# A change to a kernel

A Trainium2 kernel in Tile for eight cores. Each change is traced through the code before it is run; then its result is given, and at the end why.

## The inputs

From the reference program:

~~~python
D_MODEL = 1024
BATCH = 1
SEQ = 256
DEPTH = 2
CTX_LEN = 256
GRID_W = 64
N_MOD = 9
D_FF = 2816
NORM_EPS = 1e-6
RWKV_HEAD = 64
D_RWKV = 3 * D_MODEL // 4
RWKV_HEADS = D_RWKV // RWKV_HEAD
DECAY_RANK = 64
ICLR_RANK = 64
GATE_RANK = 128
DECAY_SCALE = 0.606531
GN_EPS = 64e-5
D_FOURIER = D_MODEL // 4
FOURIER_GROUPS = 4
FOURIER_GROUP = D_FOURIER // FOURIER_GROUPS
D_A_IN = 3 * D_RWKV + DECAY_RANK + ICLR_RANK + GATE_RANK
D_EVEN_IN = D_A_IN + D_FOURIER
D_MIX_EVEN = D_RWKV + D_FOURIER
D_CONV = 3 * D_MODEL // 4
CONV_WIDTH = 31
POOL_WIDTHS = (2, 4, 8, 16)
D_POOL = D_MODEL // 4
POOL_GROUP = D_POOL // len(POOL_WIDTHS)
D_ODD_IN = 2 * D_CONV + D_POOL
D_MIX_ODD = D_CONV + D_POOL
kernel_name = 'hybrid_rwkv7_fnet_conformer_pool_dit'
~~~

The reference program's inputs, by name, type and shape, before any split over the cores:

~~~text
x: bfloat16 [1, 256, 1024]
c: bfloat16 [1, 1024]
ctx: bfloat16 [1, 256, 1024]
c_ctx: bfloat16 [1024]
ada_w: bfloat16 [2, 1024, 9216]
ada_b: bfloat16 [2, 9216]
norm_g: bfloat16 [2, 3, 1024]
ffn1_w_gu: bfloat16 [2, 1024, 5632]
ffn1_w_down: bfloat16 [2, 2816, 1024]
ffn2_w_gu: bfloat16 [2, 1024, 5632]
ffn2_w_down: bfloat16 [2, 2816, 1024]
e_w_in: bfloat16 [1, 1024, 2816]
e_mu: bfloat16 [1, 2560]
e_w0: bfloat16 [1, 2, 768]
e_w_up: bfloat16 [1, 2, 64, 768]
e_a0: bfloat16 [1, 2, 768]
e_a_up: bfloat16 [1, 2, 64, 768]
e_g_up: bfloat16 [1, 128, 768]
e_k_k: bfloat16 [1, 768]
e_k_a: bfloat16 [1, 768]
e_r_k: bfloat16 [1, 768]
e_gn_w: bfloat16 [1, 768]
e_gn_b: bfloat16 [1, 768]
e_w_out: bfloat16 [1, 1024, 1024]
o_w_in: bfloat16 [1, 1024, 1792]
o_conv_w: bfloat16 [1, 31, 768]
o_conv_b: bfloat16 [1, 768]
o_cnorm_g: bfloat16 [1, 768]
o_pool_w: bfloat16 [1, 4, 64, 64]
o_pool_scale: bfloat16 [1, 256]
o_w_out: bfloat16 [1, 1024, 1024]
final_g: bfloat16 [1024]
~~~

## The kernel

This version passes the check below. Parts that the changes do not touch are left out, as marked.

~~~python
import numpy as np
import ml_dtypes
import concourse.bass as bass
from concourse import mybir
AX = ("core_a", "core_b", "hbm")
G8 = [list(range(8))]
BF = mybir.dt.bfloat16
F32 = mybir.dt.float32
U16 = mybir.dt.uint16
ALU = mybir.AluOpType
ACT = mybir.ActivationFunctionType
MUL, ADD, SUB, MAX = ALU.mult, ALU.add, ALU.subtract, ALU.max
def input_shard_spec():
    return {
        "x": (None, None, AX),
        "ctx": (None, None, AX),
        "norm_g": (None, None, AX),
        "final_g": (AX,),
        "ffn1_w_down": (None, AX, None),
        "ffn2_w_down": (None, AX, None),
        "o_conv_b": (None, AX),
        "o_conv_w": (None, None, AX),
# ... lines 23 to 28 left out
    same = (s // 64) == (t // 64)
    cols, off = [], {}
    def put(name, a):
        off[name] = sum(c.shape[1] for c in cols)
        cols.append(np.asarray(a, np.float32).reshape(128, -1))
# ... lines 34 to 52 left out
    cc, sc = np.cos(ang) / 128.0, -np.sin(ang) / 128.0
    put("fc", np.concatenate([np.block([[cc, z], [z, cc]]), np.block([[sc, z], [z, sc]])], 1))
    n = np.arange(256)
    at = 2 * np.pi * np.outer(n, n) / 256.0
    for tt in range(2):
# ... lines 58 to 60 left out
def _pool_table():
    out = np.zeros((4, 128, 512), np.float32)
    n = 256
    for gi, w in enumerate((2, 4, 8, 16)):
        m = np.zeros((n, n))
        for t in range(n):
            lo, hi = max(t - w // 2, 0), min(t + (w - 1 - w // 2), n - 1)
            m[lo:hi + 1, t] += 1.0 / (hi - lo + 1)
            m[t, t] -= 1.0
        out[gi] = m.reshape(2, 128, n).transpose(1, 0, 2).reshape(128, 512)
    return out.astype(ml_dtypes.bfloat16)
def _core_table():
    out = np.zeros((8, 128, 2), np.float32)
    out[:6, :, 0] = 1.0
    out[6:, :, 1] = 1.0
    return out
def kernel(tc, ins, outs):
    nc = tc.nc
    V, S, PE, GP = nc.vector, nc.scalar, nc.tensor, nc.gpsimd
# ... lines 80 to 83 left out
    with tc.tile_pool(name="sb", bufs=1) as sb, \
            tc.tile_pool(name="wk", bufs=2) as wk, \
            tc.tile_pool(name="pm", bufs=4, space=bass.MemoryType.PSUM) as pm, \
            tc.tile_pool(name="px", bufs=3, space=bass.MemoryType.PSUM) as px:
        cnt = [0]
        cur = [sb]
        GLOBAL = {"ada", "gu", "dn", "ag262", "ag132", "ag256", "a2a256", "a2a128", "snd256", "snd128", "g", "sg", "u", "act256", "act128", "rb", "dg", "sq", "bb",
                  "h0", "h1", "red", "rs", "pay262", "pay132", "hl", "gb", "xt"}
        slp = [None]
        LATE = {"gg", "bon", "b1", "bg", "gw", "fab", "sgt", "sgb", "yn", "yn2"}
        def T(shape, dt=BF, name="t"):
            cnt[0] += 1
            return cur[0].tile(shape, dt, name="%s_%d" % (name, cnt[0]))
        def W(shape, dt=BF, tag="w", bufs=2, pool=None):
            cnt[0] += 1
            if pool is not None:
                return pool.tile(shape, dt, name="%s_%d" % (tag, cnt[0]), tag=tag, bufs=bufs)
            pool = wk if tag in GLOBAL else slp[0] if tag in LATE else cur[0]
            return pool.tile(shape, dt, name="%s_%d" % (tag, cnt[0]), tag=tag, bufs=bufs)
        def MM():
            cnt[0] += 1
            return pm.tile([128, 512], F32, name="mm_%d" % cnt[0], tag="mm")
        def AU():
            cnt[0] += 1
            return px.tile([128, 512], F32, name="au_%d" % cnt[0], tag="au")
        pid = nc.sync.partition_id()
        hc = pid % 6
        last = {}
        def D(out, in_, after=None):
            i = nc.sync.dma_start(out=out, in_=in_)
            for a in ([] if after is None else [after]):
                tc.add_manual_dep(i.ins, a.ins.name,
                                  mybir.DependencyInfo(mybir.DependencyClass.Sync, mybir.DependencyReason.DATA),
                                  reason="bulk load behind an exchange")
            return i
        cst = T([128, carr.shape[1]], BF, "cst")
        def C(name, n=128):
            return cst[:, coff[name]:coff[name] + n]
# ... lines 122 to 124 left out
        zt = T([128, 128], BF, "zt")
        warmth = T([128, 1], F32, "warmth")
        S.dma_start(out=c8[:, 0, :], in_=ins["c"][0, :].rearrange("(p k) -> p k", p=128))
        S.dma_start(out=c8[:, 1, :], in_=ins["c_ctx"][:].rearrange("(p k) -> p k", p=128))
        S.dma_start(out=cst[:, 0:256], in_=cdram[:, 0:256])
# ... lines 130 to 134 left out
        def warm(n):
            ps = AU()
            for _ in range(n):
                PE.matmul(ps[:], lhsT=zt[:], rhs=zt[:].unsqueeze(1).to_broadcast([128, 4, 128]), start=True, stop=True)
        NV = 80
# ... lines 140 to 142 left out
        def vec(eng, name, src, n=1, p0=0, p1=128, after=None):
            vcol[name] = nv[0]
            i = eng.dma_start(out=vb[p0:p1, nv[0]:nv[0] + n], in_=src, allow_slow_non_contiguous=True)
            if after is not None:
                tc.add_manual_dep(i.ins, after.ins.name,
                                  mybir.DependencyInfo(mybir.DependencyClass.Sync, mybir.DependencyReason.DATA),
                                  reason="small load behind an exchange")
            nv[0] += n
        def col(ap):
            return ap.unsqueeze(1)
        def vv(name, i=0):
            return vf[:, vcol[name] + i:vcol[name] + i + 1]
# ... lines 155 to 157 left out
        def load_ada(l, js, after=None):
            for j in js:
                ada[l, j] = W([128, 8, 128], BF, "ada", 5)
                D(ada[l, j][:], ins["ada_w"][l, :, bass.ds(j * 1024 + pid * 128, 128)].rearrange("(p k) c -> p k c", p=128), after)
# ... lines 162 to 165 left out
        S.dma_start(out=vr[0:18, :], in_=ins["ada_b"].rearrange("l (j c) -> (l j) c", c=1024)[:, bass.ds(pid_a * 128, 128)])
        S.dma_start(out=vr[18:24, :], in_=ins["norm_g"].rearrange("l n p -> (l n) p"))
        D(xt[0][:], ins["x"][0].rearrange("(q p) c -> p q c", p=128))
        def load_gu(name, l, after=None, w=None, qs=(0, 1)):
            if w is None:
                w = W([128, 8, 704], BF, "gu", 2)
            for q in qs:
                D(w[:, :, q * 352:(q + 1) * 352],
                  ins[name][l, :, bass.ds(q * 2816 + pid * 352, 352)].rearrange("(k p) c -> p k c", p=128), after)
            return w
        def load_dn(name, l, after=None):
            w = W([128, 3, 1024], BF, "dn", 2)
            D(w[:, 0:2, :], ins[name][l, 0:256, :].rearrange("(k p) c -> p k c", p=128), after)
            D(w[0:96, 2, :], ins[name][l, 256:352, :], after)
            return w
# ... lines 181 to 187 left out
        mx = tc.alloc_tile_pool(name="mx", bufs=1)
        ewp = tc.alloc_tile_pool(name="ewp", bufs=1)
        ew = ewp.tile([128, 8, 768], BF, name="ew")
        wuw = mx.tile([128, 2, 128], BF, name="wuw")
        wua = mx.tile([128, 2, 128], BF, name="wua")
        gup = mx.tile([128, 128], BF, name="gup")
        ewo = mx.tile([128, 8, 128], BF, name="ewo")
        xww = mx.tile([128, 2, 256], BF, name="xww")
# ... lines 196 to 199 left out
        def load_ew(i, o, after=None):
            D(ew[:, :, 128 * i:128 * (i + 1)], ewin[:, bass.ds(o, 128)].rearrange("(k p) c -> p k c", p=128), after)
        def loads_b(after):
            D(cst[:, 256:], cdram[:, 256:], after)
            load_ada(0, (4, 3), after)
            D(ew[:, :, 384:640], ewin[:, 2304:2560].rearrange("(k p) c -> p k c", p=128), after)
            load_ew(1, hc * 128 + 768, after)
            load_ew(2, hc * 128 + 1536, after)
        def loads_vec(after):
            mu0 = ins["e_mu"][0]
            Q = nc.sync
            vec(Q, "mu_r", mu0[0:2304].rearrange("(j c) -> c j", j=3)[bass.ds(hc * 128, 128), :], 3, after=after)
            vec(Q, "mu_wg", mu0[2304:2560].rearrange("(j p) -> p j", p=128), 2, after=after)
            vec(Q, "a0", ins["e_a0"][0].rearrange("d c -> c d")[bass.ds(hc * 128, 128), :], 2, after=after)
            for nm in ("e_k_k", "e_k_a", "e_r_k", "e_gn_w", "e_gn_b"):
                vec(Q, nm, col(ins[nm][0][bass.ds(hc * 128, 128)]), after=after)
            for d in range(2):
                D(wuw[0:64, d, :], ins["e_w_up"][0, d, :, bass.ds(hc * 128, 128)], after)
                D(wuw[64:65, d, :], ins["e_w0"][0, d:d + 1, bass.ds(hc * 128, 128)], after)
                D(wua[64:128, d, :], ins["e_a_up"][0, d, :, bass.ds(hc * 128, 128)], after)
        def loads_c(after):
            load_ew(0, hc * 128, after)
            D(gup[:], ins["e_g_up"][0, :, bass.ds(hc * 128, 128)], after)
            load_ew(5, 2560 + (pid % 2) * 128, after)
            D(cm[:], mdram[bass.ds(pid, 1), :, :].rearrange("o p c -> p (o c)"), after)
            Q = nc.sync
            vec(Q, "final_g", col(ins["final_g"][:]), after=after)
            vec(Q, "cb", col(ins["o_conv_b"][0]), 1, 0, 96, after=after)
            vec(Q, "cg", col(ins["o_cnorm_g"][0]), 1, 0, 96, after=after)
            vec(Q, "ps", col(ins["o_pool_scale"][0]), 1, 96, 128, after=after)
            vec(Q, "cw", ins["o_conv_w"][0].rearrange("w c -> c w"), 31, 0, 96, after=after)
        cm = T([128, 2], F32, "cm")
        hm = T([128, 2], F32, "hm")
# ... lines 233 to 239 left out
        def order(inst, after):
            tc.add_manual_dep(inst.ins, after.ins.name,
                              mybir.DependencyInfo(mybir.DependencyClass.NoSync, mybir.DependencyReason.DATA),
                              reason="issue order")
        def do_mod(l, j, after=None):
            ps = AU()
            for k in range(8):
                m = PE.matmul(ps[:, 0:2], lhsT=ada[l, j][:, k, :], rhs=csil[:, k, :], start=(k == 0), stop=(k == 7))
                if after is not None:
                    order(m, after)
            V.tensor_scalar(mod[:, l, j, :], ps[:, 0:2], vv("ab%d" % l, j), None, op0=ADD)
            if j % 3 == 1:
                V.tensor_scalar(gsc[:, l, j // 3, :], mod[:, l, j, :], 1.0, vv("ng", 3 * l + j // 3), op0=ADD, op1=MUL)
            if j % 3 == 2:
                V.tensor_scalar(gate[:, l, j // 3, :], mod[:, l, j, :], 0.5 if j != 5 else 1.0, None, op0=MUL)
        ps = AU()
# ... lines 256 to 266 left out
        NT = {0: 256, 1: 256, 2: 128, 3: 128}
        hcur = {}
        pays = {}
        def hv(s):
            return hcur[s] if s > 0 else h[0][:]
        def stats(src, dst, np_=128, eps=1024e-6 / 8):
            sq = W([128, 256], BF, "sq")
            nt = src.shape[-1]
            if np_ < 128:
                V.memset(sq[:], 0.0)
            S.activation(sq[0:np_, 0:nt], src, ACT.Square)
            ps = AU()
            nq = nt // 128
            for q in range(nq):
                PE.matmul(ps[:, q:q + 1], lhsT=sq[:, q * 128:(q + 1) * 128], rhs=C("ones", 1), start=True, stop=True)
            return V.tensor_scalar(dst, ps[:, 0:nq], eps, None, op0=ADD)
        def allgather(pay, w, stream):
            if w == 256:
                ag = W([128, 8, 262], BF, "ag262", 2)[:, :, 0:256]
            else:
                ag = W([128, 8, w], BF, "ag%d" % w, {262: 2, 132: 3, 130: 2}.get(w, 1))[:]
            with tc.collective(replica_groups=G8, shared_outs=[ag], sems=1, stream=stream) as cc:
                inc = cc.remote_dma_broadcast_einops(ag.bitcast(U16), pay[:].bitcast(U16), remote_sem=cc.sems[0], repeat="R p f -> S p R f")
                last["trig"] = cc.last_trigger
                cc.wait_inc(cc.sems[0], inc, acquire=[ag])
            return ag
        def alltoall(src, stream, nt, after=None):
            if nt == 256:
                ag = W([128, 8, 262], BF, "ag262", 2)[:, :, 0:256]
            else:
                ag = W([128, 8, nt], BF, "a2a%d" % nt, 2)[:]
            with tc.collective(replica_groups=G8, shared_outs=[ag], sems=1, stream=stream) as cc:
                inc = cc.remote_dma_broadcast_einops(ag, src[:], remote_sem=cc.sems[0], rearrange="R p S f -> S p R f")
                last["trig"] = cc.last_trigger
                if after is not None:
                    order(cc.last_trigger, after)
                cc.wait_inc(cc.sems[0], inc, acquire=[ag])
            return ag
        def norm_send(s, l, n):
            nt, ms = NT[s], int(s == 1)
            w = nt + 2 + nt // 64
            pay = W([128, w], BF, "pay%d" % w, 3)
            src = hv(s)
            V.tensor_scalar(pay[:, 0:nt], src, gsc[:, l, n, ms:ms + 1], None, op0=MUL)
            V.tensor_copy(pay[:, nt:nt + 1], mod[:, l, 3 * n, ms:ms + 1])
            V.memset(pay[:, nt + 1:nt + 2], 0.0)
            last["pay%d" % s] = stats(src, pay[:, nt + 2:w].bitcast(F32))
            return allgather(pay, w, "s%d" % s)
        def rstd_tok(st):
            nq = st.shape[-1]
            red = W([128, 2], F32, "red")
            last["red"] = V.reduce_sum(red[:, 0:nq], st.rearrange("p r t -> p t r"), axis=mybir.AxisListType.X)
            rs = W([128, 2], F32, "rs")
            GP.tensor_tensor(rs[:, 0:nq], red[:, 0:nq], nhalf[:, 0:nq], op=ALU.pow)
            return rs
        def rstd_bcast(st, nch):
            nq = st.shape[-1]
            rs = rstd_tok(st)
            hl = W([128, 2, 2], BF, "hl")
            V.tensor_scalar(hl[:, 0, 0:nq], rs[:, 0:nq], float(np.sqrt(nch)), None, op0=MUL)
            V.scalar_tensor_tensor(hl[:, 1, 0:nq], rs[:, 0:nq], float(np.sqrt(nch)), hl[:, 0, 0:nq], op0=MUL, op1=SUB)
            ps = AU()
            for q in range(nq):
                for e in range(2):
                    PE.matmul(ps[:, q * 128:(q + 1) * 128], lhsT=hl[:, e, q:q + 1].to_broadcast([128, 128]), rhs=C("ident"),
                              start=(e == 0), stop=(e == 1))
            rb = W([128, 256], F32, "rb", 3)
            S.copy(rb[:, 0:nq * 128], ps[:, 0:nq * 128])
            return rb
        MT = ((0, 128), (128, 128), (256, 96))
        def ffn(s, l, n, gu, dn, hn, bbs=None, own=True, split=False):
            nt, ms = NT[s], int(s == 1)
            ag = pays[s]
# ... lines 340 to 378 left out
            def evac(m2, ps):
                dst = snd[:, m2 * per:m2 * per + per, :].rearrange("p a b -> p (a b)")
                if m2 % 2 == 0:
                    S.copy(dst, ps[:])
                else:
                    last["dve"] = last["snd%d" % s] = V.tensor_copy(dst, ps[:])
            def down(ps, m2, e, i):
                m = m2 * per + e
                m0, mn = MT[i]
                last["dn%d" % s] = PE.matmul(ps[:, e * nt:(e + 1) * nt], lhsT=dn[0:mn, i, m * 128:(m + 1) * 128], rhs=act[0:mn, i, :],
                                             start=(i == 0 and (e == 0 or nt == 256)), stop=(i == 2), skip_group_check=(nt == 128))
# ... lines 390 to 418 left out
        PEQ = {mybir.EngineType.PE}
        def step(g, k=1):
            for _ in range(k):
                next(g)
        def send(s, l, n):
            pays[s] = norm_send(s, l, n)
        def set_halves():
            hcur[2], hcur[3] = h[0][:, 0:128], h[0][:, 128:256]
# ... lines 427 to 462 left out
        def outproj(pay, w, gcol, s, l):
            ag = allgather(pay, 256, "s%d" % s)
            ps = AU()
            for k in range(8):
                PE.matmul(ps[:, 0:256], lhsT=w[:, k, :], rhs=ag[:, k, :], start=(k == 0), stop=(k == 7))
            hn = W([128, 256], F32, "h%d" % s, 3 - s)
            V.scalar_tensor_tensor(hn[:], ps[:, 0:256], gcol, h[s][:], op0=MUL, op1=ADD)
            h[s] = hn
        half_ka = T([128, 4], F32, "half_ka")
        ha0 = T([128, 2], F32, "ha0")
        mus = T([128, 5, 2], F32, "mus")
        rkb = T([128, 128], BF, "rkb")
        def mixer_consts():
            order(V.tensor_copy(hm[:], C("hm", 2)), last["pay1"])
            order(V.tensor_copy(vf[:, 24:36], vb[:, 24:36]), last["pay1"])
            V.tensor_scalar(half_ka[:, 0:1], vv("e_k_a"), 0.5, None, op0=MUL)
            V.tensor_scalar(half_ka[:, 1:2], vv("e_k_a"), -0.5, 1.0, op0=MUL, op1=ADD)
            V.tensor_scalar(ha0[:], vf[:, vcol["a0"]:vcol["a0"] + 2], 0.5, None, op0=MUL)
            m5 = vf[:, vcol["mu_r"]:vcol["mu_r"] + 5]
            V.tensor_scalar(mus[:, :, 0], m5, -1.0, 1.0, op0=MUL, op1=ADD)
            V.tensor_scalar(mus[:, :, 1], m5, 0.5, None, op0=MUL)
            V.tensor_scalar(rkb[:], C("blk"), vv("e_r_k"), None, op0=MUL)
        def proj(ag, rb, w0, mi):
            ps = MM()
            for k in range(8):
                last["proj0"] = PE.matmul(ps[:, 0:257], lhsT=ew[:, k, w0:w0 + 128], rhs=ag[:, k, 0:257], start=(k == 0), stop=(k == 7))
            bb = W([128, 1], F32, "zb", 3, pool=ewp)
            V.tensor_copy(bb[:], ps[:, 256:257])
            if mi is None:
                t0 = W([128, 256], F32, "zt", 2, pool=ewp)
                V.tensor_tensor(t0[:], ps[:, 0:256], rb[:], op=MUL)
                z = T([128, 256], BF, "z")
                S.activation(z[:], t0[:], ACT.Identity, bias=bb[:])
                return z
            zp = W([128, 258], BF, "zp", 3, pool=ewp)
            V.tensor_scalar(zp[:, 0:258:257], ps[:, 256:257].to_broadcast([128, 2]), -1.0, None, op0=MUL)
            V.tensor_tensor(zp[:, 1:257], ps[:, 0:256], rb[:], op=MUL)
            sh = W([128, 256], BF, "zsh", 3, pool=ewp)
            V.tensor_tensor(sh[:], zp[:, 0:256], zp[:, 2:258], op=ADD)
            t1 = W([128, 256], BF, "zt1", 3, pool=ewp)
            S.activation(t1[:], zp[:, 1:257], ACT.Identity, scale=mus[:, mi, 0:1], bias=bb[:])
            z = T([128, 256], BF, "z")
            V.scalar_tensor_tensor(z[:], sh[:], mus[:, mi, 1:2], t1[:], op0=MUL, op1=ADD)
            return z
        def rsq_heads(sq, scale, lo, tag):
            ps = AU()
            for q in range(2):
                PE.matmul(ps[:, 2 * q:2 * q + 2], lhsT=sq[:, q * 128:(q + 1) * 128], rhs=C("hm", 2), start=True, stop=True)
            t = W([128, 4], F32, tag + "a", 2)
            V.tensor_scalar(t[:], ps[:, 0:4], scale, lo, op0=MUL, op1=(MAX if scale == 1.0 else ADD))
            t2 = W([128, 4], F32, tag + "b", 2)
            GP.tensor_tensor(t2[:], t[:], nhalf[:], op=ALU.pow)
            wx = W([128, 4, 64], BF, tag + "w", 2)
            V.tensor_copy(wx[:], t2[:].unsqueeze(2).to_broadcast([128, 4, 64]))
            po = AU()
            for q in range(2):
                PE.matmul(po[:, q * 128:(q + 1) * 128], lhsT=wx[:, 2 * q:2 * q + 2, :].rearrange("p h x -> p (h x)"), rhs=C("ident"), start=True, stop=True)
            return po
        def features(s, f):
            lat = s == 0
            ag = pays[s]
            rb = rstd_bcast(ag[:, :, 258:262].bitcast(F32), 1024)
            yield
            wad = proj(ag, rb, 384, 3)
            yield
            k = proj(ag, rb, 128, 1)
            yield
            S.activation(xww[0:64, s, :], wad[0:64, :], ACT.Tanh)
            pw_ = MM()
            for q in range(2):
                PE.matmul(pw_[:, q * 256:(q + 1) * 256], lhsT=xww[:, s, q * 128:(q + 1) * 128], rhs=wuw[:].rearrange("p d c -> p (d c)"), start=True, stop=True)
            thw = W([128, 2, 2, 128], BF, "thw", 1, pool=ewp)
            S.activation(thw[:].rearrange("p q d c -> p (q d c)"), pw_[:], ACT.Tanh, scale=0.5)
            yield
            pcs = MM()
            for d in range(2):
# ... lines 539 to 542 left out
            LS = -0.3032655
# ... lines 544 to 565 left out
            for d in range(2):
                S.activation(tha[:, d, :], pa_[:, d * 256:(d + 1) * 256], ACT.Tanh, bias=ha0[:, d:d + 1], scale=0.5)
            v = proj(ag, rb, 256, 2)
            yield
            f["k"], f["v"] = k, v
            if lat:
                f["r"] = proj(ag, rb, 0, 0)
            kk = W([128, 256], BF, "kk", 1, pool=ewp)
            V.tensor_tensor(kk[:], kkr[:], prn[:, 0:256], op=MUL)
            yield
            kke = W([128, 2, 256], BF, "kke", 1, pool=ewp)
            for hh in range(2):
                V.tensor_scalar(kke[:, hh, :], kk[:], hm[:, hh:hh + 1], None, op0=MUL)
            aa = W([128, 2, 256], BF, "aa", 1, pool=ewp)
            V.tensor_scalar(aa[:], tha[:], 0.5, 0.5, op0=MUL, op1=ADD)
            kf = W([128, 2, 256], BF, "kf", 1, pool=ewp)
            V.tensor_scalar(kf[:], tha[:], half_ka[:, 0:1], half_ka[:, 1:2], op0=MUL, op1=ADD)
            def b2(t):
                return t[:].unsqueeze(1).to_broadcast([128, 2, 256])
            kd = T([128, 2, 256], BF, "kd")
            bq = W([128, 2, 256], BF, "bq", 1, pool=ewp)
            V.tensor_tensor(kd[:], kf[:], b2(k), op=MUL)
            V.tensor_tensor(bq[:], aa[:], b2(kk), op=MUL)
            kx = T([128, 2, 256], BF, "kx")
            qx = T([128, 2, 256], BF, "qx")
            last["kx%d" % s] = V.tensor_tensor(kx[:], kd[:], wi[:], op=MUL)
            V.tensor_tensor(qx[:], bq[:], wi[:], op=MUL)
            f["kx"], f["qx"] = kx, qx
            yield
            ng_ = 4 if lat else 2
            pr = T([128, 2, ng_, 256], BF, "pr")
            if lat:
                re = W([128, 2, 256], BF, "re", 1, pool=ewp)
                for hh in range(2):
                    S.activation(re[:, hh, :], f["r"][:], ACT.Copy, scale=hm[:, hh:hh + 1])
            def v5(a):
                return a.rearrange("p h (c t) -> p h c t", t=64)
            for d in range(2):
                ex = we[:, d, :, 0:64] if d == 0 else we[:, d, :, 1:65]
                ic = we[:, d, :, 1:65] if d == 0 else we[:, d, :, 0:64]
                for hh in range(2):
                    V.tensor_tensor(pr[:, d, hh, :].rearrange("p (c t) -> p c t", t=64), kke[:, hh, :].rearrange("p (c t) -> p c t", t=64), ex, op=MUL)
                    if lat:
                        V.tensor_tensor(pr[:, d, 2 + hh, :].rearrange("p (c t) -> p c t", t=64), re[:, hh, :].rearrange("p (c t) -> p c t", t=64), ic, op=MUL)
            f["pr"] = pr
            yield
            if lat:
                ksum = W([128, 256], BF, "ksum", 1, pool=ewp)
                GP.tensor_tensor(ksum[:], kd[:, 0, :], kd[:, 1, :], op=ADD)
                xx = W([128, 256], BF, "xx", 1, pool=mx)
                last["xx"] = GP.tensor_tensor(xx[:], ksum[:], f["r"][:], op=MUL)
                gd = proj(ag, rb, 512, 4)
                fu = proj(ag, rb, 640, None)
                def later():
                    sgt = W([128, 256], BF, "sgt", 1)
                    S.activation(sgt[:], gd[:], ACT.Tanh, scale=0.5)
                    sgb = W([128, 256], BF, "sgb", 1)
                    V.tensor_scalar(sgb[:], sgt[:], 0.5, 0.5, op0=MUL, op1=ADD)
                    ps = AU()
                    PE.matmul(ps[:, 0:256], lhsT=gup[:], rhs=sgb[:], start=True, stop=True)
                    gg = W([128, 256], F32, "gg", 1)
                    V.tensor_scalar(gg[:], ps[:, 0:256], cm[:, 0:1], None, op0=MUL)
                    ps = AU()
                    PE.matmul(ps[:, 0:256], lhsT=rkb[:], rhs=xx[:], start=True, stop=True)
                    bon = W([128, 256], F32, "bon", 1)
                    V.tensor_tensor(bon[:], ps[:, 0:256], v[:], op=MUL)
                    b1 = W([128, 256], F32, "b1", 1)
                    V.scalar_tensor_tensor(b1[:], bon[:], vv("e_gn_b"), gg[:], op0=ADD, op1=MUL)
                    fb = fourier(fu)
                    bg = W([128, 256], F32, "bg", 1)
                    V.scalar_tensor_tensor(bg[:], fb[:, 0:256], cm[:, 1:2], b1[:], op0=MUL, op1=ADD)
                    gw = W([128, 256], F32, "gw", 1)
                    V.tensor_scalar(gw[:], gg[:], vv("e_gn_w"), None, op0=MUL)
                    f["bg"], f["gw"] = bg, gw
                f["later"] = later
        def scan_group(s, d, f, X, Y, res):
            lat = s == 0
            P_ = slp[0] if lat else mx
            pr, kx, qx, v = f["pr"], f["kx"], f["qx"], f["v"]
            ng_ = 4 if lat else 2
            ncol = ng_ * 128
            ve = f.setdefault("ve", {})
            kqe = W([128, 2, 2, 2, 128], BF, "kqe", 2, pool=P_)
            pb = W([128, 4, 128], BF, "pb", 2, pool=P_)
            aq = W([128, 2, ng_, 128], BF, "aq%d" % ng_, 2, pool=P_)
            ak = W([128, 2, ng_, 128], BF, "ak%d" % ng_, 2, pool=P_)
            if lat:
                mk = C("ms%d" % d, 256).rearrange("p (a t) -> p a t", a=2).unsqueeze(2).to_broadcast([128, 2, 2, 128])
            else:
                mk = C("ms%d" % d).unsqueeze(1).to_broadcast([128, 2, 128])
            def bc(m, n):
                return m.unsqueeze(1).to_broadcast([128, n, 128])
            def mv(a):
                return a.rearrange("p (a h) t -> p a h t", a=2) if lat else a
            for b in range(2):
# ... lines 661 to 664 left out
                V.tensor_tensor(mv(aq[:, b]), mv(pq[:, 0:ncol].rearrange("p (g t) -> p g t", t=128)), mk, op=MUL)
                V.tensor_tensor(mv(ak[:, b]), mv(pk[:, 0:ncol].rearrange("p (g t) -> p g t", t=128)), mk, op=MUL)
                ps = MM()
                m3 = PE.matmul(ps[:, 0:128], lhsT=kx[:, d, sl], rhs=C("ident"), start=True, stop=True)
                if lat:
                    for m in (m1, m2, m3):
                        order(m, last["proj0"])
                PE.matmul(ps[:, 128:256], lhsT=qx[:, d, sl], rhs=C("ident"), start=True, stop=True)
                PE.matmul(ps[:, 256:384], lhsT=pr[:, d, 0, sl], rhs=C("ident"), start=True, stop=False)
                PE.matmul(ps[:, 256:384], lhsT=pr[:, d, 1, sl], rhs=C("ident"), start=False, stop=True)
                if b not in ve:
                    PE.matmul(ps[:, 384:512], lhsT=v[:, sl], rhs=C("ident"), start=True, stop=True)
                    t = T([128, 128], BF, "ve")
                    S.copy(t[:], ps[:, 384:512])
                    ve[b] = t
                for c in range(2):
                    S.activation(kqe[:, b, c].rearrange("p a x -> p (a x)"), ps[:, 0:256], ACT.Copy, scale=hm[:, c:c + 1])
                S.copy(pb[:, 2 * b:2 * b + 2, 0:64], ps[:, 256:384].rearrange("p (h x) -> p h x", x=64))
            yield
            li = W([128, 4, 128], BF, "li", 2, pool=P_)
            V.tensor_tensor(li[:].rearrange("p (b h) t -> p b h t", b=2), aq[:, :, 0:2, :],
                            C("ident").unsqueeze(1).unsqueeze(1).to_broadcast([128, 2, 2, 128]), op=ADD)
            tt = W([128, 4, 128], BF, "tt", 4, pool=P_)
            V.tensor_tensor(tt[:], li[:], bc(C("sn1"), 4), op=MUL)
            ps = MM()
            for u in range(4):
                PE.matmul(ps[:, u * 128:(u + 1) * 128], lhsT=tt[:, u, :], rhs=C("ident"), start=True, stop=True)
            tn = W([128, 4, 128], BF, "tn", 4, pool=P_)
            S.copy(tn[:].rearrange("p u t -> p (u t)"), ps[:])
            ps = MM()
            for u in range(4):
                b, hh = divmod(u, 2)
                PE.matmul(ps[:, u * 64:(u + 1) * 64], lhsT=ak[:, b, hh, :], rhs=ve[b][:, hh * 64:hh * 64 + 64], start=True, stop=True)
            V.tensor_copy(pb[:, :, 64:128], ps[:, 0:256].rearrange("p (u x) -> p u x", x=64))
            yield
            for l in range(2, 7):
                pn = MM()
                for u in range(4):
                    PE.matmul(pn[:, u * 128:(u + 1) * 128], lhsT=li[:, u, :], rhs=tn[:, u, :], start=True, stop=True)
                n2 = W([128, 4, 128], BF, "n2", 3, pool=P_)
                V.tensor_tensor(n2[:], pn[:].rearrange("p (u t) -> p u t", u=4), bc(C("sn%d" % l), 4), op=MUL)
                yield
                pb_ = MM()
                for u in range(4):
                    PE.matmul(pb_[:, u * 128:(u + 1) * 128], lhsT=n2[:, u, :], rhs=tt[:, u, :], start=True, stop=True)
                if l < 6:
                    pa_ = MM()
                    for u in range(4):
                        PE.matmul(pa_[:, u * 128:(u + 1) * 128], lhsT=tt[:, u, :], rhs=n2[:, u, :], start=True, stop=True)
                    tn = W([128, 4, 128], BF, "tn", 4, pool=P_)
                    S.copy(tn[:].rearrange("p u t -> p (u t)"), pa_[:])
                tt = W([128, 4, 128], BF, "tt", 4, pool=P_)
                S.copy(tt[:].rearrange("p u t -> p (u t)"), pb_[:])
                yield
            ps = MM()
            for u in range(4):
                last["tt%d" % s] = PE.matmul(ps[:, u * 128:(u + 1) * 128], lhsT=tt[:, u, :], rhs=pb[:, u, :], start=True, stop=True)
            ge = W([128, 2, 128], BF, "ge", 2, pool=P_)
            he = W([128, 2, 128], BF, "he", 2, pool=P_)
            p4 = ps[:].rearrange("p (u x) -> p u x", u=4)
            S.mul(ge[:].rearrange("p b (h x) -> p (b h) x", h=2), p4[:, :, 0:64], -1.0)
            V.tensor_scalar(he[:].rearrange("p b (h x) -> p (b h) x", h=2), p4[:, :, 64:128], -1.0, None, op0=MUL)
            yield
            phi = W([128, 4, 128], BF, "phi", 2, pool=P_)
            for b in range(2):
                pp = MM()
                PE.matmul(pp[:, 0:256], lhsT=C("ident"), rhs=bc(C("ident"), 2), start=True, stop=False)
                PE.matmul(pp[:, 0:256], lhsT=ge[:, b, :], rhs=kqe[:, b, :, 1, :], start=False, stop=True)
                S.copy(phi[:, 2 * b:2 * b + 2, :].rearrange("p c x -> p (c x)"), pp[:, 0:256])
            if lat:
                rft = W([128, 2, 128], BF, "rft", 2, pool=P_)
                ps = MM()
                for b in range(2):
                    PE.matmul(ps[:, b * 256:(b + 1) * 256], lhsT=ge[:, b, :], rhs=aq[:, b, 2:4, :], start=True, stop=True)
                for hh in range(2):
                    r_ = slice(hh * 64, hh * 64 + 64)
                    V.tensor_tensor(rft[r_, :, :], ps[r_, :].rearrange("p (b h t) -> p b h t", b=2, h=2)[:, :, hh, :],
                                    pr[r_, d, 2 + hh, :].rearrange("p (b t) -> p b t", b=2), op=ADD)
                for b in range(2):
                    yo = Y[:].rearrange("p (h t) -> p h t", h=2)[:, :, b * 128:(b + 1) * 128]
                    PE.matmul(yo, lhsT=ve[b][:], rhs=ak[:, b, 2:4, :], start=False, stop=False, skip_group_check=True)
                    PE.matmul(yo, lhsT=he[:, b, :], rhs=aq[:, b, 2:4, :], start=False, stop=False, skip_group_check=True)
            yield
            gh = last["tt%d" % s]
            X = X[d] if lat else None
            for ci in (range(4) if d == 0 else range(3, -1, -1)):
                b, c = divmod(ci, 2)
                if lat:
                    PE.matmul(Y[:].rearrange("p (h t) -> p h t", h=2)[:, :, ci * 64:(ci + 1) * 64], lhsT=X[:],
                              rhs=rft[:, b, c * 64:c * 64 + 64].unsqueeze(1).to_broadcast([128, 2, 64]),
                              start=False, stop=False, skip_group_check=True)
                    if ci == (3 if d == 0 else 0):
                        break
                ps = AU()
                order(PE.matmul(ps[:, 0:128], lhsT=kqe[:, b, c, 0, :], rhs=ve[b][:], start=True, stop=False), last.get("rec%d" % d, gh))
                PE.matmul(ps[:, 0:128], lhsT=kqe[:, b, c, 1, :], rhs=he[:, b, :], start=False, stop=(X is None))
                if X is not None:
                    last["rec%d" % d] = PE.matmul(ps[:, 0:128], lhsT=phi[:, ci, :], rhs=X[:], start=False, stop=True)
                Xn = W([128, 128], BF, "X%d" % d, 3, pool=P_)
                V.scalar_tensor_tensor(Xn[:], ps[:, 0:128], f["wcs"][:, d, ci, :], C("blk"), op0=MUL, op1=MUL)
                X = Xn
                yield
            res[d] = X
        def lockstep(gens):
            gens = list(gens)
            while gens:
                for g_ in list(gens):
                    try:
                        next(g_)
                    except StopIteration:
                        gens.remove(g_)
        def fourier(u):
            ab = W([128, 2, 256], BF, "fab", 1)
            for tt in range(2):
                ps = AU()
                PE.matmul(ps[:, 0:256], lhsT=u[:, tt * 128:(tt + 1) * 128], rhs=C("fc", 256), start=True, stop=True)
                V.tensor_copy(ab[:, tt, :], ps[:, 0:256])
            ps = AU()
            i = 0
            for tt in range(2):
                for q, nm in ((0, "ct"), (1, "st")):
                    PE.matmul(ps[:, 0:256], lhsT=ab[:, tt, q * 128:(q + 1) * 128], rhs=C("%s%d" % (nm, tt), 256), start=(i == 0), stop=(i == 3))
                    i += 1
            return ps
        w_od = {}
        def hook_ctx(after):
            pass
        def hook_lat(after):
            load_ada(0, (2,), after)
            dn0.append(load_dn("ffn1_w_down", 0, after))
            loads_b(after)
        def loads_d(after):
            D(ewo[:], ins["e_w_out"][0, :, bass.ds(pid * 128, 128)].rearrange("(k p) c -> p k c", p=128), after)
            load_ada(0, (5, 6, 7, 8), after)
            w_od["gu1"] = load_gu("ffn2_w_gu", 0, after)
            w_od["dn1"] = load_dn("ffn2_w_down", 0, after)
            w_od["gu2"] = load_gu("ffn1_w_gu", 1, after)
            w_od["dn2"] = load_dn("ffn1_w_down", 1, after)
            D(ow[:, :, 0:96],owin[:, bass.ds(pid * 96, 96)].rearrange("(k p) c -> p k c", p=128))
            D(ow[:, :, 96:192],owin[:, bass.ds(768 + pid * 96, 96)].rearrange("(k p) c -> p k c", p=128))
            D(ow[:, :, 192:256],
                             owin[:, bass.ds(1536 + (pid // 2) * 64, 64)].rearrange("(k p) c -> p k c", p=128))
            D(owo[0:96, :, :],ins["o_w_out"][0, 0:768, bass.ds(pid * 128, 128)].rearrange("(k p) c -> p k c", p=96))
            D(owo[96:128, :, :],ins["o_w_out"][0, 768:1024, bass.ds(pid * 128, 128)].rearrange("(k p) c -> p k c", p=32))
            D(pw[0:64, 96:128],ins["o_pool_w"][0, bass.ds(pid // 2, 1), :, bass.ds((pid % 2) * 32, 32)].rearrange("o c d -> (o c) d"))
            D(pbm[:],pdram[bass.ds(pid // 2, 1), :, :].rearrange("o p (a t) -> p (o a) t", a=2))
            load_ada(1, (0, 1, 2), after)
        dn0 = []
        def ffn_pair():
            hcur[1] = h[1][:]
            set_halves()
            for s in (1, 2, 3):
                send(s, 0, 0)
            hook_lat(last["pay3"])
            h1n = W([128, 256], F32, "h1", 2)
            h0n = W([128, 256], F32, "h0", 3)
            bbs = []
            c = ffn(1, 0, 0, gu0, dn0[0], h1n, bbs=[])
            a = ffn(2, 0, 0, gu0, dn0[0], h0n, bbs=bbs)
            b = ffn(3, 0, 0, gu0, dn0[0], h0n, bbs=bbs, own=False, split=True)
            step(c)
            step(a)
            for j in (2, 4, 3):
                do_mod(0, j)
            step(c, 2)
            loads_vec(last["snd1"])
            step(b)
            step(c)
            send(1, 0, 1)
            mixer_consts()
            step(b)
            order(S.activation(warmth[:], warmth[:], ACT.Exp), last["silu"])
            step(a, 2)
            step(b, 2)
            loads_c(last["snd3"])
            cur[0] = mx
            step(fc, NFC)
            step(a)
            step(b)
            h[0] = h0n
            pays[0] = norm_send(0, 0, 1)
            loads_d(last["pay0"])
        f_c, f_l = {}, {}
        fc = features(1, f_c)
        NFC = 3
        with tc.manual_schedule(engines=PEQ):
            ffn_pair()
        for _ in fc:
            pass
        Xs = [None, None]
        sc = [scan_group(1, d, f_c, None, None, Xs) for d in range(2)]
        fl = features(0, f_l)
        for _ in fl:
# ... lines 858 to 863 left out
        slp[0] = tc.alloc_tile_pool(name="sl", bufs=1, reuse_waits="tile")
        Yt = px.tile([128, 512], F32, name="Yt", tag="Y", bufs=1)
        order(PE.matmul(Yt[:], lhsT=C("zero"), rhs=C("ct0", 512), start=True, stop=False, skip_group_check=True), last["proj0"])
        lsc = [scan_group(0, d, f_l, Xs, Yt, [None, None]) for d in range(2)]
# ... lines 868 to 888 left out
        od = tc.alloc_tile_pool(name="od", bufs=1, reuse_waits="tile")
# ... lines 890 to 893 left out
        def filler():
            for _ in range(6):
                if taps:
                    w = taps.pop(0)
                    order(V.tensor_scalar(dgw[:, w, :], cst[0:96, coff["ident"]:coff["ident"] + 96],
                                           vf[0:96, vcol["cw"] + w:vcol["cw"] + w + 1], None, op0=MUL), last["dve"])
        w3 = {}
        def loads_3(after):
            w3["gu"] = load_gu("ffn2_w_gu", 1, after)
        with tc.manual_schedule(engines=PEQ):
            ffn_chain([(0, 2, w_od["gu1"], w_od["dn1"]), (1, 0, w_od["gu2"], w_od["dn2"])], [[], [(1, 3), (1, 4), (1, 5)]], loads_3, filler)
        ag = norm_send(0, 1, 1)
        rb = rstd_bcast(ag[:, :, 258:262].bitcast(F32), 1024)
# ... lines 907 to 941 left out
        ps = AU()
        for tt in range(2):
            PE.matmul(ps[:, tt * 128:(tt + 1) * 128], lhsT=qt[:, tt * 128:(tt + 1) * 128], rhs=pw[:], start=True, stop=True)
        V.tensor_copy(qm[:].rearrange("p a b -> p (a b)"), ps[:, 0:256])
        ps = AU()
        for tt in range(2):
            PE.matmul(ps[:, 0:256], lhsT=qm[:, tt, :], rhs=pbm[:, tt, :], start=(tt == 0), stop=(tt == 1))
        V.tensor_scalar(mix1[96:128, :], ps[96:128, 0:256], vf[96:128, vcol["ps"]:vcol["ps"] + 1], None, op0=MUL)
        rb = rstd_bcast(cag.bitcast(F32), 768)
# ... lines 951 to 974 left out
~~~

## The check

Each version is built for the chip and then run in the instruction-level simulator with its race detector on. The run must end, and the outputs must be finite and agree with the reference within bounds. A version can fail by a data race, a semaphore race, a deadlock, NaN or inf, wrong values, a read of memory that it has not written, or a refusal by the build. The simulator fills memory that was never written with NaN and refuses most reads of bytes that still belong to an earlier tile. Tile gives a tile its slot at its first write; tiles of one tag take their slots in the order in which the code first writes them, while other ready work may be reordered; a deadlock over slots is found when the kernel is built.

## Change 1, to the kernel above

~~~diff
--- before.py
+++ after.py
@@ -472,6 +472,7 @@
         ha0 = T([128, 2], F32, "ha0")
         mus = T([128, 5, 2], F32, "mus")
         rkb = T([128, 128], BF, "rkb")
+        dm = ewp.tile([128, 5, 2, 128], BF, name="dm")
         def mixer_consts():
             order(V.tensor_copy(hm[:], C("hm", 2)), last["pay1"])
             order(V.tensor_copy(vf[:, 24:36], vb[:, 24:36]), last["pay1"])
@@ -482,28 +483,34 @@
             V.tensor_scalar(mus[:, :, 0], m5, -1.0, 1.0, op0=MUL, op1=ADD)
             V.tensor_scalar(mus[:, :, 1], m5, 0.5, None, op0=MUL)
             V.tensor_scalar(rkb[:], C("blk"), vv("e_r_k"), None, op0=MUL)
-        def proj(ag, rb, w0, mi):
+            for mi in (3, 1, 2, 0, 4):
+                for e in range(2):
+                    GP.tensor_scalar(dm[:, mi, e, :], C("ident"), mus[:, mi, e:e + 1], None, op0=MUL)
+        def proj_mm(ag, w0):
             ps = MM()
             for k in range(8):
                 last["proj0"] = PE.matmul(ps[:, 0:257], lhsT=ew[:, k, w0:w0 + 128], rhs=ag[:, k, 0:257], start=(k == 0), stop=(k == 7))
+            return ps
+        def proj_post(ps, rb, mi):
             bb = W([128, 1], F32, "zb", 3, pool=ewp)
             V.tensor_copy(bb[:], ps[:, 256:257])
+            z = T([128, 256], BF, "z")
             if mi is None:
-                t0 = W([128, 256], F32, "zt", 2, pool=ewp)
+                t0 = W([128, 256], F32, "zt", 1, pool=ewp)
                 V.tensor_tensor(t0[:], ps[:, 0:256], rb[:], op=MUL)
-                z = T([128, 256], BF, "z")
                 S.activation(z[:], t0[:], ACT.Identity, bias=bb[:])
                 return z
             zp = W([128, 258], BF, "zp", 3, pool=ewp)
+            V.tensor_tensor(zp[:, 1:257], ps[:, 0:256], rb[:], op=MUL)
             V.tensor_scalar(zp[:, 0:258:257], ps[:, 256:257].to_broadcast([128, 2]), -1.0, None, op0=MUL)
-            V.tensor_tensor(zp[:, 1:257], ps[:, 0:256], rb[:], op=MUL)
-            sh = W([128, 256], BF, "zsh", 3, pool=ewp)
-            V.tensor_tensor(sh[:], zp[:, 0:256], zp[:, 2:258], op=ADD)
-            t1 = W([128, 256], BF, "zt1", 3, pool=ewp)
-            S.activation(t1[:], zp[:, 1:257], ACT.Identity, scale=mus[:, mi, 0:1], bias=bb[:])
-            z = T([128, 256], BF, "z")
-            V.scalar_tensor_tensor(z[:], sh[:], mus[:, mi, 1:2], t1[:], op0=MUL, op1=ADD)
+            p2 = AU()
+            PE.matmul(p2[:, 0:256], lhsT=dm[:, mi, 0, :], rhs=zp[:, 1:257], start=True, stop=False)
+            PE.matmul(p2[:, 0:256], lhsT=dm[:, mi, 1, :], rhs=zp[:, 0:256], start=False, stop=False)
+            PE.matmul(p2[:, 0:256], lhsT=dm[:, mi, 1, :], rhs=zp[:, 2:258], start=False, stop=True)
+            S.activation(z[:], p2[:, 0:256], ACT.Identity, bias=bb[:])
             return z
+        def proj(ag, rb, w0, mi):
+            return proj_post(proj_mm(ag, w0), rb, mi)
         def rsq_heads(sq, scale, lo, tag):
             ps = AU()
             for q in range(2):
@@ -521,11 +528,11 @@
         def features(s, f):
             lat = s == 0
             ag = pays[s]
+            pz = [proj_mm(ag, 384), proj_mm(ag, 128)]
             rb = rstd_bcast(ag[:, :, 258:262].bitcast(F32), 1024)
             yield
-            wad = proj(ag, rb, 384, 3)
-            yield
-            k = proj(ag, rb, 128, 1)
+            wad = proj_post(pz[0], rb, 3)
+            k = proj_post(pz[1], rb, 1)
             yield
             S.activation(xww[0:64, s, :], wad[0:64, :], ACT.Tanh)
             pw_ = MM()
@@ -573,9 +580,6 @@
             kk = W([128, 256], BF, "kk", 1, pool=ewp)
             V.tensor_tensor(kk[:], kkr[:], prn[:, 0:256], op=MUL)
             yield
-            kke = W([128, 2, 256], BF, "kke", 1, pool=ewp)
-            for hh in range(2):
-                V.tensor_scalar(kke[:, hh, :], kk[:], hm[:, hh:hh + 1], None, op0=MUL)
             aa = W([128, 2, 256], BF, "aa", 1, pool=ewp)
             V.tensor_scalar(aa[:], tha[:], 0.5, 0.5, op0=MUL, op1=ADD)
             kf = W([128, 2, 256], BF, "kf", 1, pool=ewp)
@@ -594,19 +598,20 @@
             yield
             ng_ = 4 if lat else 2
             pr = T([128, 2, ng_, 256], BF, "pr")
-            if lat:
-                re = W([128, 2, 256], BF, "re", 1, pool=ewp)
-                for hh in range(2):
-                    S.activation(re[:, hh, :], f["r"][:], ACT.Copy, scale=hm[:, hh:hh + 1])
+            for d in range(2):
+                for hh in range(ng_):
+                    zr = slice(64, 128) if hh % 2 == 0 else slice(0, 64)
+                    GP.memset(pr[zr, d, hh, :], 0.0)
             def v5(a):
-                return a.rearrange("p h (c t) -> p h c t", t=64)
+                return a.rearrange("p (c t) -> p c t", t=64)
             for d in range(2):
                 ex = we[:, d, :, 0:64] if d == 0 else we[:, d, :, 1:65]
                 ic = we[:, d, :, 1:65] if d == 0 else we[:, d, :, 0:64]
                 for hh in range(2):
-                    V.tensor_tensor(pr[:, d, hh, :].rearrange("p (c t) -> p c t", t=64), kke[:, hh, :].rearrange("p (c t) -> p c t", t=64), ex, op=MUL)
+                    r_ = slice(hh * 64, hh * 64 + 64)
+                    V.tensor_tensor(v5(pr[r_, d, hh, :]), v5(kk[r_, :]), ex[r_], op=MUL)
                     if lat:
-                        V.tensor_tensor(pr[:, d, 2 + hh, :].rearrange("p (c t) -> p c t", t=64), re[:, hh, :].rearrange("p (c t) -> p c t", t=64), ic, op=MUL)
+                        V.tensor_tensor(v5(pr[r_, d, 2 + hh, :]), v5(f["r"][r_, :]), ic[r_], op=MUL)
             f["pr"] = pr
             yield
             if lat:
@@ -624,7 +629,7 @@
                     ps = AU()
                     PE.matmul(ps[:, 0:256], lhsT=gup[:], rhs=sgb[:], start=True, stop=True)
                     gg = W([128, 256], F32, "gg", 1)
-                    V.tensor_scalar(gg[:], ps[:, 0:256], cm[:, 0:1], None, op0=MUL)
+                    S.activation(gg[:], ps[:, 0:256], ACT.Copy, scale=cm[:, 0:1])
                     ps = AU()
                     PE.matmul(ps[:, 0:256], lhsT=rkb[:], rhs=xx[:], start=True, stop=True)
                     bon = W([128, 256], F32, "bon", 1)
@@ -645,8 +650,8 @@
             ng_ = 4 if lat else 2
             ncol = ng_ * 128
             ve = f.setdefault("ve", {})
-            kqe = W([128, 2, 2, 2, 128], BF, "kqe", 2, pool=P_)
-            pb = W([128, 4, 128], BF, "pb", 2, pool=P_)
+            tq = [W([128, 512], BF, "tq", 4, pool=P_) for _ in range(2)]
+            bv = W([128, 4, 64], BF, "bv", 2, pool=P_)
             aq = W([128, 2, ng_, 128], BF, "aq%d" % ng_, 2, pool=P_)
             ak = W([128, 2, ng_, 128], BF, "ak%d" % ng_, 2, pool=P_)
             if lat:
@@ -672,14 +677,12 @@
                 PE.matmul(ps[:, 128:256], lhsT=qx[:, d, sl], rhs=C("ident"), start=True, stop=True)
                 PE.matmul(ps[:, 256:384], lhsT=pr[:, d, 0, sl], rhs=C("ident"), start=True, stop=False)
                 PE.matmul(ps[:, 256:384], lhsT=pr[:, d, 1, sl], rhs=C("ident"), start=False, stop=True)
+                nq = 384
                 if b not in ve:
                     PE.matmul(ps[:, 384:512], lhsT=v[:, sl], rhs=C("ident"), start=True, stop=True)
-                    t = T([128, 128], BF, "ve")
-                    S.copy(t[:], ps[:, 384:512])
-                    ve[b] = t
-                for c in range(2):
-                    S.activation(kqe[:, b, c].rearrange("p a x -> p (a x)"), ps[:, 0:256], ACT.Copy, scale=hm[:, c:c + 1])
-                S.copy(pb[:, 2 * b:2 * b + 2, 0:64], ps[:, 256:384].rearrange("p (h x) -> p h x", x=64))
+                    ve[b] = tq[b][:, 384:512]
+                    nq = 512
+                S.copy(tq[b][:, 0:nq], ps[:, 0:nq])
             yield
             li = W([128, 4, 128], BF, "li", 2, pool=P_)
             V.tensor_tensor(li[:].rearrange("p (b h) t -> p b h t", b=2), aq[:, :, 0:2, :],
@@ -695,7 +698,7 @@
             for u in range(4):
                 b, hh = divmod(u, 2)
                 PE.matmul(ps[:, u * 64:(u + 1) * 64], lhsT=ak[:, b, hh, :], rhs=ve[b][:, hh * 64:hh * 64 + 64], start=True, stop=True)
-            V.tensor_copy(pb[:, :, 64:128], ps[:, 0:256].rearrange("p (u x) -> p u x", x=64))
+            V.tensor_copy(bv[:], ps[:, 0:256].rearrange("p (u x) -> p u x", x=64))
             yield
             for l in range(2, 7):
                 pn = MM()
@@ -718,7 +721,9 @@
                 yield
             ps = MM()
             for u in range(4):
-                last["tt%d" % s] = PE.matmul(ps[:, u * 128:(u + 1) * 128], lhsT=tt[:, u, :], rhs=pb[:, u, :], start=True, stop=True)
+                b, hh = divmod(u, 2)
+                PE.matmul(ps[:, u * 128:u * 128 + 64], lhsT=tt[:, u, :], rhs=tq[b][:, 256 + hh * 64:320 + hh * 64], start=True, stop=True)
+                last["tt%d" % s] = PE.matmul(ps[:, u * 128 + 64:(u + 1) * 128], lhsT=tt[:, u, :], rhs=bv[:, u, :], start=True, stop=True)
             ge = W([128, 2, 128], BF, "ge", 2, pool=P_)
             he = W([128, 2, 128], BF, "he", 2, pool=P_)
             p4 = ps[:].rearrange("p (u x) -> p u x", u=4)
@@ -729,7 +734,9 @@
             for b in range(2):
                 pp = MM()
                 PE.matmul(pp[:, 0:256], lhsT=C("ident"), rhs=bc(C("ident"), 2), start=True, stop=False)
-                PE.matmul(pp[:, 0:256], lhsT=ge[:, b, :], rhs=kqe[:, b, :, 1, :], start=False, stop=True)
+                for c in range(2):
+                    PE.matmul(pp[:, c * 128:(c + 1) * 128], lhsT=ge[c * 64:c * 64 + 64, b, :], rhs=tq[b][c * 64:c * 64 + 64, 128:256],
+                              start=False, stop=True, skip_group_check=True)
                 S.copy(phi[:, 2 * b:2 * b + 2, :].rearrange("p c x -> p (c x)"), pp[:, 0:256])
             if lat:
                 rft = W([128, 2, 128], BF, "rft", 2, pool=P_)
@@ -742,7 +749,7 @@
                                     pr[r_, d, 2 + hh, :].rearrange("p (b t) -> p b t", b=2), op=ADD)
                 for b in range(2):
                     yo = Y[:].rearrange("p (h t) -> p h t", h=2)[:, :, b * 128:(b + 1) * 128]
-                    PE.matmul(yo, lhsT=ve[b][:], rhs=ak[:, b, 2:4, :], start=False, stop=False, skip_group_check=True)
+                    PE.matmul(yo, lhsT=ve[b], rhs=ak[:, b, 2:4, :], start=False, stop=False, skip_group_check=True)
                     PE.matmul(yo, lhsT=he[:, b, :], rhs=aq[:, b, 2:4, :], start=False, stop=False, skip_group_check=True)
             yield
             gh = last["tt%d" % s]
@@ -756,8 +763,9 @@
                     if ci == (3 if d == 0 else 0):
                         break
                 ps = AU()
-                order(PE.matmul(ps[:, 0:128], lhsT=kqe[:, b, c, 0, :], rhs=ve[b][:], start=True, stop=False), last.get("rec%d" % d, gh))
-                PE.matmul(ps[:, 0:128], lhsT=kqe[:, b, c, 1, :], rhs=he[:, b, :], start=False, stop=(X is None))
+                r_ = slice(c * 64, c * 64 + 64)
+                order(PE.matmul(ps[:, 0:128], lhsT=tq[b][r_, 0:128], rhs=ve[b][r_, :], start=True, stop=False), last.get("rec%d" % d, gh))
+                PE.matmul(ps[:, 0:128], lhsT=tq[b][r_, 128:256], rhs=he[r_, b, :], start=False, stop=(X is None))
                 if X is not None:
                     last["rec%d" % d] = PE.matmul(ps[:, 0:128], lhsT=phi[:, ci, :], rhs=X[:], start=False, stop=True)
                 Xn = W([128, 128], BF, "X%d" % d, 3, pool=P_)
@@ -778,7 +786,7 @@
             for tt in range(2):
                 ps = AU()
                 PE.matmul(ps[:, 0:256], lhsT=u[:, tt * 128:(tt + 1) * 128], rhs=C("fc", 256), start=True, stop=True)
-                V.tensor_copy(ab[:, tt, :], ps[:, 0:256])
+                S.copy(ab[:, tt, :], ps[:, 0:256])
             ps = AU()
             i = 0
             for tt in range(2):
@@ -838,15 +846,15 @@
             step(b, 2)
             loads_c(last["snd3"])
             cur[0] = mx
-            step(fc, NFC)
+            step(fc)
             step(a)
             step(b)
+            step(fc)
             h[0] = h0n
             pays[0] = norm_send(0, 0, 1)
             loads_d(last["pay0"])
         f_c, f_l = {}, {}
         fc = features(1, f_c)
-        NFC = 3
         with tc.manual_schedule(engines=PEQ):
             ffn_pair()
         for _ in fc:
~~~

### Trace

1. The diff, hunk by hunk.
 - `dm` [128,5,2,128] BF joins `ewp`, and `mixer_consts` fills it with ten GpSimd `tensor_scalar` writes.
 - `proj` splits into `proj_mm` (MM bank) and `proj_post` (AU bank `p2`, three matmuls). `zsh` and `zt1` go; `zt` drops to one buffer.
 - `features` issues two `proj_mm` before `rstd_bcast`.
 - `kke` and `re` go; `pr` gets GpSimd zeros on one half and VectorE products on the other.
 - `gg` and the Fourier `ab` copy move to ScalarE.
 - `kqe`, `pb` and `ve` tiles become `tq` (tag bufs 4) and `bv`.
 - The solve, `phi` and recurrence matmuls read slices of `tq`; `phi` and the recurrence use 64 partitions.
 - `ffn_pair` steps `fc` once before and once after `step(a)`, `step(b)`.

2. Who writes `dm` before its read? `GP.tensor_scalar(dm[:, mi, e, :], C("ident"), mus[:, mi, e:e + 1], ...)` covers mi 0 to 4 and e 0 and 1. `mus` is written just above it. `mixer_consts()` runs before the first `step(fc)`, so Tile sees write then read. All operands lie in SBUF, which GpSimd may access.

3. Does the new `proj_post` give the old value? Old: `mus1*(zp[t-1]+zp[t+1]) + mus0*zp[t] + bb`. New: the diagonal `dm[...,0,:]` on `zp[:, 1:257]`, and `dm[...,1,:]` on `zp[:, 0:256]` and `zp[:, 2:258]`, with start on the first and stop on the last, then bias `bb`. Columns 0 and 257 still get minus the bias. The terms agree, with mixing factors now rounded to bf16. The 2-byte offset of `zp[:, 1:257]` is element-aligned.

4. Can the two early projections starve the MM pool? `pz` holds two of four `mm` banks across `step(a)` and `step(b)`. Their readers are `V.tensor_copy(bb...)` and two VectorE writes of `zp`, which need `rb`. The `rb` matmuls stand before the steps of a and b in the PE order, and only PE is in `PEQ`. VectorE can therefore release both banks without any later matmul. Part of `ffn` is left out, so its own bank holding cannot be counted; no cycle shows in the printed lines.

5. Is `pr` fully written? For hh=0, `zr` is 64:128 and `r_` is 0:64; for hh=1 they swap. For lat, hh=2 and 3 follow the same parity, and `2 + hh` fills them. Every byte is written once. Both SBUF inputs of each product start at partition 0, or both at 64, so the quadrant hazard on two-input VectorE instructions does not arise. The masks `hm` split at 64 as `rft[r_]` does.

6. Space: `ewp` gains 2560 B for `dm` and loses 1536 + 1536 + 1024 + 1024 + 1024 B. Per scan pool, `kqe` (4096) and `pb` (2048) give way to `tq` (4×1024) and `bv` (2×512). Both shrink.

7. `tq` slots and unwritten columns. Group d=0 takes two tiles and d=1 two: four slots for four tiles. In d=0, b=0 and b=1 copy 512 columns and set `ve[b] = tq[b][:, 384:512]`. In d=1, `b in ve` holds, `nq` is 384, and columns 384:512 of its own tile are never read, because `ve[b]` still names d=0's tile. The lat pair uses another pool and its own `f`, so the same count holds.

8. Solve matmuls: for u=3, b=1 and hh=1, the rhs is `tq[1][:, 320:384]`, the bytes formerly in `pb[:, 3, 0:64]`; `bv[:, 3, :]` supplies the other 64 columns. Each is a complete group on disjoint columns and nothing accumulates, so repeated starts in the bank lose no data.

9. `phi`, for b=0. `pp[:, 0:256]` is one MM bank. The identity matmul uses all 128 rows with start. Then c=0 uses `lhsT=ge[0:64, b, :]` with `tq[b][0:64, 128:256]` into `pp[:, 0:128]`; c=1 uses partitions 64:128 into `pp[:, 128:256]`. The sums equal the masked ones, and the has_written bits set by the identity make both add.

10. Are those two writes ordered in time? The operands' start partitions choose the row groups: rows 0-63 for c=0, rows 64-127 for c=1. Both write output partitions 0-127 of the same bank, and they are adjacent in the code with nothing between them that PE must wait for. The Trainium skill (TensorE) states that matmuls in different row groups run concurrently, starting about 4 ns apart; 128 columns take over 50 ns. The Trainium skill (PSUM) states that different row tiles may not access one bank at once, that the ISA does not prevent it, and that disjoint columns collide too. In-order start and end does not remove the overlap. Tile gives two TensorE instructions queue order only, which is enough except across row tiles. No line separates c=0 from c=1. The suspicion stands: a PSUM bank conflict for every b, in every scan group.

11. Recurrence: `tq[b][r_, 0:128]` and `tq[b][r_, 128:256]` within one `ps` use the same rows, since both take the same c. The following `phi[:, ci, :]` uses all rows, so it cannot run beside them. The next ci takes a new AU tile. With d=0 at c=0 and d=1 at c=1 in lockstep, the row tiles differ but the banks do too. This place is clean.

12. ScalarE changes: `S.activation(gg[:], ps..., ACT.Copy, scale=cm[:, 0:1])` reads PSUM with a per-partition scale, the form the removed `kqe` copies used. `S.copy(ab...)` is a legal PSUM read. The lines between `features(0)` and the `sl` pool are left out, so the release of `ewp` cannot be checked.

13. Weighing: values, bytes and slots close. The one open fault is the pair of `phi` matmuls on different row tiles into one `pp` bank, first met in the context scan. The forecast is a PSUM bank conflict reported as a data race. The doubt is whether the check models concurrency between row tiles; if it does not, the version should give correct values and pass.

Verdict before the run: it fails with a data race (chance of passing: 45 in 100).

### Result

The version failed with a data race.

~~~text
concourse.bass_interp.WorkerRaceCondition: Worker process crashed during simulation: 1 (exit code 1), 2 (exit code 1), 3 (exit code 1), 4 (exit code 1), 5 (exit code 1), 6 (exit code 1), 7 (exit code 1), 8 (exit code 1)
Worker 1 raised bass_rust.PsumBankConflict: PSUM bank conflict (core 0): PE WRITE(mm_400_1678) and the earlier PE WRITE(mm_400_1678) both use PSUM bank 1, partitions 0-31, and nothing orders them: the earlier instruction is PE instruction #1424 and engine PE is only synchronized with PE instructions through #1390. PSUM collision: two Tensor Engine matmuls from different row tiles (stationary operands at SBUF partitions 0 and 64, tiling mode 64x128) write the same PSUM bank quadrant (partitions 0-127 and 0-127) without ordering. The PE array runs different row tiles of one tiling mode concurren [cut]
Prior Instruction I-1680 :  PE Matmult out=[dt.float32@mm_400_1678_set:[[512, 128], [1, 128]]] in=[dt.bfloat16@tq_205_997_set+128:[[512, 64], [1, 128]], dt.bfloat16@ge_386_1632_set:[[256, 64], [1, 128]]] start_tensor_calc=False stop_tensor_calc=True tile_size=(64, 128) tile_position=(0, 0) ldweights=False  layer=timed_kernel
Current Instruction I-1681 :  PE Matmult out=[dt.float32@mm_400_1678_set+128:[[512, 128], [1, 128]]] in=[dt.bfloat16@tq_205_997_set+32896:[[512, 64], [1, 128]], dt.bfloat16@ge_386_1632_set+16384:[[256, 64], [1, 128]]] start_tensor_calc=False stop_tensor_calc=True tile_size=(64, 128) tile_position=(64, 0) ldweights=False  update:S[PE_88]+=3 layer=timed_kernel
Prior Instruction Traceback:
File "kernel.py", line 876, in kernel
lockstep(sc + lsc)
File "kernel.py", line 781, in lockstep
next(g_)
File "kernel.py", line 738, in scan_group
PE.matmul(pp[:, c * 128:(c + 1) * 128], lhsT=ge[c * 64:c * 64 + 64, b, :], rhs
~~~

## Trying a fix

Step 10 of the trace found this: I-1680 and I-1681 are the c=0 and c=1 `phi` matmuls, positions (0, 0) and (64, 0), both writing mm_400_1678 in PSUM bank 1. A repair must give each row tile its own bank. The message is cut.

~~~diff
--- before.py
+++ after.py
@@ -732,11 +732,11 @@
             yield
             phi = W([128, 4, 128], BF, "phi", 2, pool=P_)
-            for b in range(2):
+            for c in range(2):
                 pp = MM()
                 PE.matmul(pp[:, 0:256], lhsT=C("ident"), rhs=bc(C("ident"), 2), start=True, stop=False)
-                for c in range(2):
-                    PE.matmul(pp[:, c * 128:(c + 1) * 128], lhsT=ge[c * 64:c * 64 + 64, b, :], rhs=tq[b][c * 64:c * 64 + 64, 128:256],
+                for b in range(2):
+                    PE.matmul(pp[:, b * 128:(b + 1) * 128], lhsT=ge[c * 64:c * 64 + 64, b, :], rhs=tq[b][c * 64:c * 64 + 64, 128:256],
                               start=False, stop=True, skip_group_check=True)
-                S.copy(phi[:, 2 * b:2 * b + 2, :].rearrange("p c x -> p (c x)"), pp[:, 0:256])
+                S.copy(phi[:].rearrange("p (b c) x -> p b c x", c=2)[:, :, c, :], pp[:, 0:256].rearrange("p (b x) -> p b x", b=2))
             if lat:
                 rft = W([128, 2, 128], BF, "rft", 2, pool=P_)
~~~

Each `pp` now takes one row tile only: c=0 fills one bank for both b, c=1 another, with still two `MM()` tiles and two copies. Block b of bank c lands in `phi[:, 2 * b + c, :]`, the index the recurrence reads as `ci`. Its strided destination is element-aligned SBUF. The remaining risks are a full-array matmul followed by a 64-row one in one bank, which the recurrence also has, and faults in left-out lines. A pass is likely. Chance of passing: 85 in 100.

The patched version stopped with an error in the simulator.

~~~text
concourse.bass_interp.WorkerFailure: Worker process crashed during simulation: 1 (exit code 1), 2 (exit code 1), 3 (exit code 1), 4 (exit code 1), 5 (exit code 1), 6 (exit code 1), 7 (exit code 1), 8 (exit code 1)
Worker 1 raised RuntimeError: Attempt to read from psum tensor mm_400_1678 but that data is in the middle of an accumulation group.
(The other workers' errors are in this exception's `raised`, and on stderr.)
~~~

### A second try, on top of the first

The bank conflict no longer shows; the run now stops at the read of mm_400_1678, a fault the conflict hid. The first cause held, but the patch fell short. In the `phi` loop the identity matmul writes `pp[:, 0:256]` with `start=True, stop=False` and so opens a checked accumulation group. The matmuls that should close it carry `stop=True` but also `skip_group_check=True`, so evidently the group stays open when `S.copy` reads `pp[:, 0:256]`. Before the change one matmul over all 256 columns closed it; change 1 split that matmul into 128-column blocks and added the flag. A repair must give each block its own group: identity with start, then the row-tile matmul with stop on the same columns, both checked. The second start clears bits after the first sum is complete and leaves its data.

~~~diff
--- before.py
+++ after.py
@@ -734,8 +734,8 @@
             for c in range(2):
                 pp = MM()
-                PE.matmul(pp[:, 0:256], lhsT=C("ident"), rhs=bc(C("ident"), 2), start=True, stop=False)
                 for b in range(2):
+                    PE.matmul(pp[:, b * 128:(b + 1) * 128], lhsT=C("ident"), rhs=C("ident"), start=True, stop=False)
                     PE.matmul(pp[:, b * 128:(b + 1) * 128], lhsT=ge[c * 64:c * 64 + 64, b, :], rhs=tq[b][c * 64:c * 64 + 64, 128:256],
-                              start=False, stop=True, skip_group_check=True)
+                              start=False, stop=True)
                 S.copy(phi[:].rearrange("p (b c) x -> p b c x", c=2)[:, :, c, :], pp[:, 0:256].rearrange("p (b x) -> p b x", b=2))
             if lat:
~~~

Each 128-column block is opened and closed over the same bytes before the next block starts, so the copy reads two closed groups, now under the check. Each bank still holds one row tile. Two more identity matmuls per scan group are added; bank count and values stay. The recurrence already mixes 64-row and 128-row matmuls in one checked group. What remains is a later fault in the scans or in left-out lines. Chance of passing: 86 in 100.

The patched version passed the check.

The run confirms that the bank conflict and the open group are both gone; the patched version was not run on a chip. The patch cures the fault, keeps the 64-partition contraction, and gives up the adjacency of the two row tiles and one wide identity matmul per bank. "A repair must give each row tile its own bank" is false: a wait between the two writes would also order them. The first try's "which the recurrence also has" is false as to the order: the recurrence issues its 64-row matmuls first and the full-array one after them. The second try's "A repair must give each block its own group" is too strong: the has_written bits make the wide identity and the two row-tile matmuls add up on a chip as they stood, so the separate groups answer only the simulator's check, and there they are one cure, not the only one. No other place to mend shows.

## Why change 1 failed

The deciding rule is in the Trainium skill's TensorE and PSUM pages: different row tiles of one tiling mode run concurrently and may not write one bank and quadrant unsynchronised. Before the change, one matmul per `pp` contracted all 128 partitions of `ge[:, b, :]` with masked `kqe`, so there was no second row tile.

The second fault has its own rule. The simulator refuses a read of PSUM inside an accumulation group that a checked matmul opened, and the failed run fits the reading that a matmul with `skip_group_check=True` does not close such a group, even with `stop=True`. The second try dropped the flag and also narrowed the identity to the same columns, so the runs do not tell which of the two was needed. That is the simulator's bookkeeping: the PSUM page gives `last_mm` no observable effect on hardware, and the identity matmul had set the bits, so both blocks would add.

The bank conflict would harm a chip: the PSUM page measured error 1004 for two row tiles of one mode in one bank and quadrant at four or more fp32 columns. Here there are 128 per matmul.

The trace in hindsight. Step 10 decided it, naming the two row groups, the one `pp` bank and the queue order that does not separate them.

One detail of step 4 is false: of the two VectorE writes of `zp`, only the `tensor_tensor` into `zp[:, 1:257]` needs `rb`, while the write of columns 0 and 257 reads `ps` alone. Its conclusion about the two banks stands. Step 13's "The one open fault" is false too: the first try's run showed a second, the accumulation group of `pp` still open at the read. Step 9 followed the has_written bits, which do add, but not the group's closing. Recounted: `dm` is 5·2·128·2 = 2560 B, the `ewp` losses sum to 6144 B, and the scan tags go from 6144 B to 5120 B.

The result settles step 13's doubt whether the check models row-tile concurrency: it does. That the context scan meets the conflict first is likely, since `lockstep(sc + lsc)` puts `sc` first, but the message does not say which group. Steps 4 and 12 left `ffn`'s bank holding and the release of `ewp` open over left-out lines. The patched version leaves those places as they are and passes the check. Step 11's clean recurrence also stands unchanged there.

To carry over. When a masked 128-partition contraction is split into matmuls on partition halves, check that matmuls of one tiling mode from different row tiles never write the same PSUM bank and quadrant without a wait or an explicit drain between them, even at disjoint columns; and check that every accumulation group opened under the group check is also closed under it before it is read.
